# A change to a kernel

A Trainium2 kernel in Tile. Each change is traced through the code before it is run; then its result is given, and at the end why.

## The inputs

From the reference program:

~~~python
D_MODEL = 1024
BATCH = 1
SEQ = 512
DEPTH = 1
RWKV_HEADS = 4
RWKV_HEAD_DIM = 64
RWKV_WIDTH = RWKV_HEADS * RWKV_HEAD_DIM
DECAY_LORA = 64
AAA_LORA = 64
GATE_LORA = 128
RWKV_LN_EPS = 64e-5
FOX_HEADS = 4
FOX_HEAD_DIM = 64
FOX_WIDTH = FOX_HEADS * FOX_HEAD_DIM
MLA_HEADS = 4
QK_NOPE_DIM = 128
QK_ROPE_DIM = 64
V_HEAD_DIM = 128
Q_LORA_RANK = 384
KV_LORA_RANK = 256
MLA_WIDTH = MLA_HEADS * V_HEAD_DIM
ROPE_THETA = 10000.0
N_BRANCHES = 3
D_FF = 4 * D_MODEL
Q_BLOCK = 128
NORM_EPS = 1e-6
MASK_VALUE = -1e30
RWKV_COLS = 3 * RWKV_WIDTH + DECAY_LORA + AAA_LORA + GATE_LORA
FOX_COLS = 3 * FOX_WIDTH + FOX_HEADS
MLA_COLS = Q_LORA_RANK + KV_LORA_RANK + QK_ROPE_DIM
GATE_COLS = N_BRANCHES * D_MODEL
IN_COLS = RWKV_COLS + FOX_COLS + MLA_COLS + GATE_COLS
kernel_name = 'hybrid_rwkv7_fox_mla_gated_decoder'
_first_inputs = setup_inputs
~~~

The reference program's inputs, by name, type and shape:

~~~text
x: float32 [1, 512, 1024]
c: float32 [1, 1024]
positions: int32 [1, 512]
w_in: float32 [1, 1024, 5572]
mu_shift: float32 [1, 1024]
w0: float32 [1, 256]
w_decay_up: float32 [1, 64, 256]
a0: float32 [1, 256]
w_aaa_up: float32 [1, 64, 256]
w_gate_up: float32 [1, 128, 256]
k_k: float32 [1, 256]
k_a: float32 [1, 256]
r_k: float32 [1, 4, 64]
ln_x_g: float32 [1, 256]
ln_x_b: float32 [1, 256]
b_forget: float32 [1, 4]
q_norm_g: float32 [1, 384]
w_q_up: float32 [1, 384, 768]
kv_norm_g: float32 [1, 256]
w_kv_up: float32 [1, 256, 1024]
w_branch_a: float32 [1, 256, 1024]
w_branch_b: float32 [1, 256, 1024]
w_branch_c: float32 [1, 512, 1024]
w_out: float32 [1, 1024, 1024]
w_mod: float32 [1, 1024, 6144]
b_mod: float32 [1, 6144]
norm_mix_pre: float32 [1, 1024]
norm_mix_post: float32 [1, 1024]
norm_ffn_pre: float32 [1, 1024]
norm_ffn_post: float32 [1, 1024]
w_ffn_up: float32 [1, 1024, 4096]
w_ffn_down: float32 [1, 4096, 1024]
~~~

## The kernel

This version passes the check below. Parts that the changes do not touch are left out, as marked.

~~~python
import math
from contextlib import ExitStack
import numpy as np
import concourse.bacc as bacc
import concourse.bass as bass
import concourse.tile as tile
from concourse import mybir
from concourse.bass_utils import run_bass_kernel_spmd
from concourse.masks import make_identity
F32 = mybir.dt.float32
F32R = mybir.dt.float32r
BF16 = mybir.dt.bfloat16
# ... lines 13 to 19 left out
P = 128
S = 512
NT = S // P
D = 1024
NB = D // P
# ... lines 25 to 28 left out
MLA_SCALE = 192 ** -0.5
# ... lines 30 to 32 left out
FFN_GROUPS = (13, 13, 6)
HALF_F = 6
HC = 16
WARM = 6
# ... lines 37 to 43 stand in the diff
def _layout(fields):
    at, spans = 0, {}
    for name, n in fields:
        spans[name] = (at, n)
# ... lines 48 to 59 left out
def _two_pi_parts():
    rest, parts = 2.0 * math.pi, []
    for _ in range(3):
# ... lines 63 to 66 left out
class Builder:
    def __init__(self, nc, tc, a, out, taps=None):
        self.nc, self.tc, self.a, self.out, self.taps = nc, tc, a, out, taps or {}
    def tap(self, name, ap):
        if name in self.taps:
            self.nc.sync.dma_start(self.taps[name], ap)
    def col(self, name, i=0, n=1):
        return self.cols[:, COLS[name][0] + i:COLS[name][0] + i + n]
    def cst(self, name):
        at, n = CST[name]
        return self.cstt[:, at:at + n]
    def sml(self, name, n=1):
        return self.sm.tile([P, n], F32, tag="sm", name=name)
    def hilo(self, hi, lo, src, scale=None):
        nc = self.nc
        if scale is None:
            nc.scalar.activation(hi, src, AF.Copy)
            nc.vector.tensor_tensor(lo, src, hi.bitcast(F32), ALU.subtract)
        else:
            nc.scalar.activation(hi, src, AF.Copy, scale=scale)
            nc.vector.scalar_tensor_tensor(lo, src, scale, hi.bitcast(F32), ALU.mult, ALU.subtract)
    def stream(self, src, piece, pool=None, step=None):
        nc, pool = self.nc, pool or self.wp
        total = src.shape[1]
        step = step or max(piece, (1024 // piece) * piece)
        for at in range(0, total, step):
            n = min(step, total - at)
            raw = self.wp.tile([P, n], F32, tag="wr", name="wraw", bufs=3)
            nc.sync.dma_start(raw, src[:, at:at + n])
            for b in range(0, n, piece):
                m = min(piece, n - b)
                hi = pool.tile([P, m], F32R, tag="wh", name="whi")
                lo = pool.tile([P, m], F32R, tag="wl", name="wlo")
                self.hilo(hi, lo, raw[:, b:b + m])
                yield hi, lo
# ... lines 102 to 104 left out
        mm(out, lhs[0], rhs[1], start=False, stop=False)
        mm(out, lhs[1], rhs[0], start=False, stop=stop)
    def block(self, ps, w, h, kbs, cols=slice(0, S), at=0):
        n = len(kbs)
# ... lines 109 to 129 stand in the diff
            enter = ctx.enter_context
            self.cp = enter(tc.tile_pool(name="cp", bufs=1))
            self.sm = enter(tc.tile_pool(name="sm", bufs=24))
            self.wp = enter(tc.tile_pool(name="wp", bufs=2))
# ... lines 134 to 139 left out
            self.ident = cp.tile([P, P], F32, name="ident")
            make_identity(nc, self.ident)
            self.ones = cp.tile([P, P], F32, name="ones")
            nc.vector.memset(self.ones, 1.0)
            self.eps = cp.tile([P, 1], F32, name="eps")
            nc.vector.memset(self.eps, EPS)
# ... lines 146 to 151 left out
    def conditioning(self, pool):
# ... lines 153 to 155 left out
        th = pool.tile([P, D], F32, name="th")
        nc.scalar.activation(th, self.crow, AF.Tanh, scale=0.5)
# ... lines 158 to 161 left out
        self.nc.vector.scalar_tensor_tensor(w, w, 0.5, self.crow, ALU.mult, ALU.mult, accum_out=dst)
    def mod_col_pool(self, dst, w):
        self.nc.gpsimd.tensor_tensor(w, w, self.crow, ALU.mult)
        self.nc.scalar.activation(w, w, AF.Copy, scale=0.5, accum_out=dst)
    def mod_stream(self):
        for n, (i, d) in enumerate((i, d) for i in (2, 3, 4, 5) for d in range(NB)):
# ... lines 168 to 174 stand in the diff
            yield
    def some_mods(self, n):
        for _ in range(n):
            next(self.modgen, None)
    def finish_mods(self):
        nc = self.nc
        for _ in self.modgen:
            pass
        for i, g in ((2, "gpost"), (5, "fpost")):
            nc.vector.tensor_tensor(self.mod[i], self.mod[i], self.col(f"b{i}", 0, NB), ALU.add)
            nc.vector.tensor_tensor(self.mod[i], self.mod[i], self.col(g, 0, NB), ALU.mult)
        b3 = self.sml("b3", NB)
        nc.vector.tensor_scalar(b3, self.col("b3", 0, NB), 1.0, None, ALU.add)
        nc.vector.tensor_tensor(self.mod[3], self.mod[3], b3, ALU.add)
        nc.vector.tensor_tensor(self.mod[3], self.mod[3], self.col("fpre", 0, NB), ALU.mult)
        nc.vector.tensor_tensor(self.mod[4], self.mod[4], self.col("b4", 0, NB), ALU.add)
        self.gain_rows = {}
        for i in (2, 5):
            ps = self.prw.tile([P, S], F32, tag="rw", name="prow")
            nc.tensor.transpose(ps[0:NB, 0:P], self.mod[i], self.ident)
# ... lines 195 to 198 left out
            self.gain_rows[i] = dst.rearrange("d p -> (d p)")[None, :].broadcast_to([P, D])
    def rope_tables(self, pool):
# ... lines 201 to 208 left out
        nc.vector.tensor_tensor(ang, posf[:, :, None].broadcast_to(shp),
                                self.col("invf", 0, 32)[:, None, :].broadcast_to(shp), ALU.mult)
# ... lines 211 to 222 left out
    def mixer(self):
        nc, tc, a = self.nc, self.tc, self.a
        right = lambda name, **kw: tc.tile_pool(name=name, bufs=1, side="right", reuse_waits="tile", **kw)
        psum = lambda name, bufs: tc.tile_pool(name=name, bufs=bufs, space=PSUM, reuse_waits="tile")
        with ExitStack() as yst:
            with ExitStack() as ps0:
                pz = ps0.enter_context(psum("pz", 7))
# ... lines 230 to 232 left out
                zps = self.startup(pz, pm)
# ... lines 234 to 238 left out
                self.attn_inputs(pz, zps)
            with ExitStack() as ps1:
# ... lines 241 to 247 left out
                with psum("pry", 5) as self.prw, right("bp") as self.bp:
# ... lines 249 to 252 left out
                    with tc.tile_pool(name="wa", bufs=2) as self.wap:
# ... lines 254 to 256 left out
    def fill(self, us):
        self.credit += us
        while self.credit > 0 and self.fillers and self.fillers[0][0] <= self.step:
            self.credit -= next(self.fillers[0][1], None) or self.drop()
        self.credit = min(self.credit, 0.0)
    def drop(self):
        self.fillers.pop(0)
        return 0.0
    def finish(self, steps):
        while any(s is steps for _, s in self.fillers):
            next(self.fillers[0][1], None) or self.drop()
    def pieces(self, jobs):
        for src, piece in jobs:
            yield from self.stream(src, piece)
# ... lines 271 to 273 left out
    def block_steps(self, ps, w, h, kbs, at=0):
        for i, kb in enumerate(kbs):
            sl = slice(at + i * P, at + (i + 1) * P)
            self.mm3(ps, (w[0][:, sl], w[1][:, sl]), (h[0][kb], h[1][kb]), i == 0, i == len(kbs) - 1)
            if i < len(kbs) - 1:
                yield MM3
    def acct(self):
        return self.acc.tile([P, S], F32, tag="acc", name="acc")
    def startup(self, pz, pm):
        nc, tc, a = self.nc, self.tc, self.a
        with tc.tile_pool(name="sp", bufs=1, side="right") as sp:
# ... lines 285 to 291 left out
            bc = pm.tile([P, S], F32, tag="m", name="bc")
            warm = sp.tile([P, S], F32, name="warm")
            nc.gpsimd.memset(warm, 0.0)
            for i in range(WARM):
                nc.tensor.matmul(bc, self.ones, warm, start=True, stop=True)
            ssum = sp.tile([P, S], F32, name="ssum")
            nc.scalar.activation(ssum, x[0], AF.Square)
            for d in range(1, NB):
                sq = sp.tile([P, S], F32, tag="sq", name="sq", bufs=2)
                nc.scalar.activation(sq, x[d], AF.Square)
# ... lines 302 to 308 stand in the diff
                wm = sp.tile([P, 2, D], F32, tag="wm", name="wm", bufs=3)
                nc.sync.dma_start(wm, a["wmod"][:, d, 0:2, :])
                if d == 2:
                    nc.sync.dma_start(self.cstt, a["cst"])
                raw = self.wp.tile([P, 896], F32, tag="wr", name="wraw", bufs=3)
# ... lines 314 to 318 left out
                nc.vector.scalar_tensor_tensor(A, acc[0], b1[:, d:d + 1], self.col("gpre", d), ALU.add, ALU.mult)
                nc.vector.tensor_tensor(B, acc[1], self.col("b1", d), ALU.add)
                t = sp.tile([P, S], F32, tag="ht", name="ht", bufs=2)
                nc.vector.scalar_tensor_tensor(t, x[d], A, bc, ALU.mult, ALU.mult)
                hi = self.hp.tile([P, S], F32R, tag="h", name=f"hh{d}")
                lo = self.hp.tile([P, S], F32R, tag="h", name=f"hl{d}")
                nc.scalar.activation(hi, t, AF.Identity, bias=B)
# ... lines 326 to 328 left out
                whi = self.wp.tile([P, 896], F32R, tag="wh", name="whi")
                wlo = self.wp.tile([P, 896], F32R, tag="wl", name="wlo")
                self.hilo(whi, wlo, raw)
                for i in range(7):
                    sl = slice(i * P, (i + 1) * P)
                    self.mm3(zps[i], (whi[:, sl], wlo[:, sl]), (hi, lo), d == 0, d == NB - 1)
            self.tap("hhi0", self.h[0][0].bitcast(F32))
        return zps
    def attn_inputs(self, pz, zps):
        nc, a, ap = self.nc, self.a, self.ap
        wk = lambda name: ap.tile([P, S], F32, tag="wk", name=name, bufs=5)
        self.wk = wk
        h = self.h
        lraw = [ap.tile([P, 3, S], F32, tag="pth", name="lraw", bufs=2) for _ in range(2)]
        lat = [lraw[i // 3][:, i % 3] for i in range(5)]
        for i in range(5):
            nc.scalar.activation(lat[i], zps[i], AF.Copy)
        self.qk = lambda name: ap.tile([P, S], F32R, tag="qk", name=name, bufs=12)
# ... lines 347 to 353 left out
        self.fv = [[self.vt(f"fv{q}{i}") for i in range(2)] for q in "hl"]
        self.kpe = ap.tile([P, NT, 64], F32, name="kpe")
        self.lf = ap.tile([P, NT, 4], F32, name="lf")
        pn = [pz.tile([P, NCG], F32, tag="z", name=f"n{t}") for t in range(NT)]
        self.lat = [None] * 5
        norms = [self.lat_norm(pz, lat, at, n, g) for at, n, g in ((0, 3, "qg"), (3, 2, "kvg"))]
        kb = 0
        for whi, wlo in self.stream(a["wn"], NCG):
            for t in range(NT):
                sl = slice(t * P, (t + 1) * P)
                self.mm3(pn[t], (h[0][kb][:, sl], h[1][kb][:, sl]), (whi, wlo), kb == 0, kb == NB - 1)
            kb += 1
            self.some_mods(MODS_N)
            if kb in (2, 3):
# ... lines 368 to 373 stand in the diff
        for t in range(NT):
            vl = slice((t % 2) * 256, (t % 2) * 256 + 256)
            self.hilo(self.fv[0][t // 2][:, vl], self.fv[1][t // 2][:, vl], pn[t][:, 0:256])
        self.log_forget()
        gen = self.stream(a["wz"][:, 0:2 * D], D)
        for i, (dst, name, sc) in enumerate(((self.fq, "fq1", 0.125), (self.fk, "fk1", None))):
            ps = pz.tile([P, S], F32, tag="z", name="zz")
            self.block(ps, next(gen), h, range(NB))
            if i == 0:
                self.feed = self.pieces(self.attn_weights())
# ... lines 384 to 395 stand in the diff
        s = wk("ssum")
        nc.scalar.activation(s, lat[at], AF.Square)
        for i in range(1, n):
# ... lines 399 to 410 stand in the diff
            hi = ap.tile([P, S], F32R, name=f"lath{at + i}")
            lo = ap.tile([P, S], F32R, name=f"latl{at + i}")
            self.hilo(hi, lo, t)
            self.lat[at + i] = (hi, lo)
    def log_forget(self):
        nc, wk = self.nc, self.wk
# ... lines 417 to 428 left out
        self.lfx = wk("lfx").rearrange("p (t g c) -> p t g c", t=NT, g=4)
        nc.gpsimd.memset(self.lfx, 0.0)
        nc.vector.tensor_copy(self.lfx[:, :, :, 0:4], self.lf[:, :, None, :].broadcast_to([P, NT, 4, 4]))
        self.cmaskr = self.cp.tile([P, P], F32R, name="cmaskr")
        nc.gpsimd.tensor_copy(self.cmaskr, self.cst("cmask"))
        self.identr = self.cp.tile([P, P], F32R, name="identr")
        nc.gpsimd.tensor_copy(self.identr, self.ident)
        self.cq = self.qk("cq")
        self.ck = wk("ck")
        nc.gpsimd.memset(self.ck, 1.0)
        nc.gpsimd.tensor_copy(self.cq, self.ck)
    def forget_cumsum(self, pz):
        nc, cq, ck = self.nc, self.cq, self.ck
        pc = pz.tile([P, S], F32, tag="z", name="pcum")
# ... lines 443 to 446 left out
        chi = self.wk("chi").bitcast(F32R)
# ... lines 448 to 451 left out
        nc.vector.tensor_tensor(ck[96:128], chi[96:128].bitcast(F32), pc[96:128], ALU.subtract)
    def attn_weights(self):
        a = self.a
# ... lines 455 to 475 stand in the diff
            if hd < 8:
                if j == 0:
                    if hd >= 4:
# ... lines 479 to 484 stand in the diff
            self.fill(FILL_A)
            hd, j = divmod(k - 1, NT)
            if 0 <= hd < 8:
# ... lines 488 to 493 stand in the diff
        ap = self.ap
        logits, scale, vof, dst, rows = head()
        pt = [ap.tile([P, 4 * PTS + P], F32R, tag="pt" + q, name="pt" + q, bufs=2) for q in "hl"]
        return dict(logits=logits, scale=scale, vof=vof, dst=dst, rows=rows, pt=pt, p=[None] * NT)
    def softmax(self, st, j):
        nc, n, scale = self.nc, (j + 1) * P, st["scale"]
        ps = self.psc.tile([P, S], F32, tag="sc", name="sc")
        st["logits"](j, ps[:, 0:n])
        nb, den, rden = self.sml("nb"), self.sml("den"), self.sml("rden")
        nc.vector.tensor_reduce(nb, ps[:, 0:n], AX.X, ALU.max, negate=True)
        if scale != 1.0:
            nc.vector.tensor_scalar(nb, nb, scale, None, ALU.mult)
        p = self.wk("p")
        nc.scalar.activation(p[:, 0:n], ps[:, 0:n], AF.Exp, bias=nb, scale=scale, accum_out=den)
# ... lines 508 to 510 left out
    def transposes(self, st, j):
        nc, p = self.nc, st["p"][j]
        tp = self.pat.tile([P, NT, P], F32, tag="tp", name="tp")
        for kb in range(j + 1):
            nc.tensor.transpose(tp[:, kb, :], p[:, kb * P:(kb + 1) * P], self.ident)
        at = j * P if j < 2 else (j + 1) * P - PTS
        off = slice(0, P) if j < 2 else slice(PTS - P, PTS)
# ... lines 518 to 520 left out
    def attend(self, st):
        pt = st["pt"]
        pv = self.pat.tile([P, S], F32, tag="pv", name="pv")
        for kb in range(NT):
            sl = slice(kb * PTS + kb * P, kb * PTS + S)
            self.mm3(pv[:, kb * P:], st["vof"](kb), (pt[0][:, sl], pt[1][:, sl]), kb == 0, kb == NT - 1)
# ... lines 527 to 531 left out
    def fox_head(self, hd):
        def start():
            nc, cq, ck, identr, cmaskr = self.nc, self.cq, self.ck, self.identr, self.cmaskr
            if hd == 0:
                self.next_y()
            rows = slice((hd % 2) * 64, (hd % 2) * 64 + 64)
            q, k = self.fq[hd // 2], self.fk[hd // 2]
            ckh = self.qk("ckh")
            nc.vector.tensor_scalar(ckh, ck, self.col("sel", hd), None, ALU.mult)
            def logits(j, ps):
                n, ql = (j + 1) * P, slice(j * P, (j + 1) * P)
                self.mm3(ps, (q[0][rows, ql], q[1][rows, ql]), (k[0][rows, 0:n], k[1][rows, 0:n]), True, False)
                nc.tensor.matmul(ps, cq[:, ql], ckh[:, 0:n], start=False, stop=False)
                nc.tensor.matmul(ps[:, j * P:n], identr, cmaskr, start=False, stop=True)
            half = slice((hd // 2) * P, (hd // 2) * P + P)
            vof = lambda kb: tuple(f[kb // 2][:, (kb % 2) * 256:][:, half] for f in self.fv)
            return logits, 1.0, vof, hd // 2, rows
        return start
    def mla_prep(self):
        nc, a, ap, wk = self.nc, self.a, self.ap, self.wk
        def rope(src, t, nh, dst):
            c = self.cos[:, t, None, None, :].broadcast_to([P, nh, 2, 32])
            s = self.sin[:, t, None, None, :].broadcast_to([P, nh, 2, 32])
            tt = wk("rope").rearrange("p (x h two f) -> p x h two f", x=2, h=4, two=2)
            t1, t2 = tt[:, 0, 0:nh], tt[:, 1, 0:nh]
            v = src.rearrange("p (h two f) -> p h two f", h=nh, two=2)
            d = dst.rearrange("p (h two f) -> p h two f", h=nh, two=2)
            nc.vector.tensor_tensor(t1, v, c, ALU.mult)
# ... lines 560 to 565 stand in the diff
        wqr = self.weight()
        self.qr = qr = ap.tile([P, NT, 256], F32, name="qr")
        for t in range(NT):
            tl = slice(t * P, (t + 1) * P)
            ps = self.acct()
            for kb in range(3):
                wl = slice(kb * 256, kb * 256 + 256)
                self.mm3(ps[:, 0:256], (self.lat[kb][0][:, tl], self.lat[kb][1][:, tl]),
                         (wqr[0][:, wl], wqr[1][:, wl]), kb == 0, kb == 2)
            rope(ps[:, 0:256], t, 4, qr[:, t])
            yield 1.5 * MM3
        pk = self.prw.tile([P, S], F32, tag="rw", name="pk")
        for t in range(NT):
            nc.tensor.transpose(pk[0:64, t * P:(t + 1) * P], kr[:, t], self.ident)
# ... lines 580 to 585 stand in the diff
            tl = slice(t * P, (t + 1) * P)
            ps = self.acct()
            for kb in range(2):
                wl = slice(kb * S, kb * S + S)
                self.mm3(ps, (self.lat[3 + kb][0][:, tl], self.lat[3 + kb][1][:, tl]),
# ... lines 591 to 597 stand in the diff
        pq = self.prw.tile([P, S], F32, tag="rw", name="pq")
        for t in range(NT):
            nc.tensor.transpose(pq[0:64, t * P:(t + 1) * P], qr[:, t, hd * 64:hd * 64 + 64], self.ident)
        q1, q2 = self.qk("q1"), self.qk("q2")
# ... lines 602 to 604 left out
        yield 0.45
        qn, kn = (self.qk("qnh"), self.qk("qnl")), (self.qk("knh"), self.qk("knl"))
        for dst, kbs, at in ((qn, range(0, 3), 0), (kn, range(3, 5), 384)):
            ps = self.acct()
            yield from self.block_steps(ps, w, lath, kbs, at=at)
            self.hilo(*dst, ps)
            self.mq[hd] = qn, kn, q1, q2
# ... lines 612 to 618 stand in the diff
            def logits(j, ps):
                n, ql = (j + 1) * P, slice(j * P, (j + 1) * P)
                self.mm3(ps, (qn[0][:, ql], qn[1][:, ql]), (kn[0][:, 0:n], kn[1][:, 0:n]), True, False)
                nc.tensor.matmul(ps, q1[:, ql], k1[:, 0:n], start=False, stop=False)
# ... lines 623 to 629 stand in the diff
        ps = self.acct()
        yield from self.block_steps(ps, self.weight(), h, range(NB))
        if i % 2 == 0:
            z = self.pair("zr", f"zr{i}")
            self.zr += [z[:, 0:S], z[:, S:2 * S]]
        z = self.zr[i]
        nc.scalar.activation(z, ps, AF.Copy, scale=self.omu[:, i:i + 1])
        nc.vector.scalar_tensor_tensor(z[:, 1:S], ps[:, 0:S - 1], self.col("mu", i), z[:, 1:S], ALU.mult, ALU.add)
        if i == 0:
            self.tap("zr0", self.zr[0])
        yield MM3
    def rwkv(self):
        nc, tc, a = self.nc, self.tc, self.a
        with tc.tile_pool(name="rw", bufs=1, reuse_waits="tile") as rw:
            self.psum = lambda name: self.prw.tile([P, S], F32, tag="rw", name=name)
            T = lambda name, shape=(P, S), pool=rw: pool.tile(list(shape), F32, name=name)
# ... lines 646 to 658 left out
            self.fillers += [(0, self.merge_bc(d)) for d in range(NB)]
            with tc.tile_pool(name="rwa", bufs=1, reuse_waits="tile") as pool:
# ... lines 661 to 664 left out
            with tc.tile_pool(name="rwb", bufs=1, reuse_waits="tile") as pool:
                self.rwkv_inverse(pool)
                self.rwkv_merge()
            with tc.tile_pool(name="rwc", bufs=1, reuse_waits="tile") as pool:
                self.rwkv_out(pool)
                while self.fillers:
                    next(self.fillers[0][1], None) or self.drop()
    def rwkv_prep(self, pool):
        nc, psum, fill = self.nc, self.psum, self.fill
        AR, KH, BH, VN, BN, KN, AW = self.AR, self.KH, self.BH, self.VN, self.BN, self.KN, self.AW
# ... lines 675 to 677 left out
        ident = self.ident
        by_chunk = lambda x: x.rearrange("p (c t) -> p c t", c=NT)
        mm = nc.tensor.matmul
        def turned(src, dst):
            ps = psum("ptr")
            for c in range(NT):
                nc.tensor.transpose(ps[:, c * P:(c + 1) * P], src(c), ident)
            if len(dst.shape) == 3:
# ... lines 686 to 694 left out
        nc.vector.tensor_scalar(ha0, self.col("a0", 0, 2), 0.5, None, ALU.mult)
        lam = pool.tile([P, NT, 256], F32, name="lam")
        kk, av = [None] * 2, [None] * 2
        for p in range(2):
            kk[p] = W("kk")
            nc.scalar.activation(kk[p], k[p], AF.Square, scale=self.col("k_k", p))
        fill(FILL_P[0])
# ... lines 702 to 756 left out
    def rwkv_inverse(self, pool):
# ... lines 758 to 784 left out
        def values(i):
# ... lines 786 to 816 left out
    def rwkv_merge(self):
        nc, AW, ident, psum, fill = self.nc, self.AW, self.ident, self.psum, self.fill
# ... lines 819 to 868 left out
    def rwkv_out(self, pool):
        nc, psum, fill = self.nc, self.psum, self.fill
        AR, KH, BH, VN, BN, KN, AW = self.AR, self.KH, self.BH, self.VN, self.BN, self.KN, self.AW
        mm = nc.tensor.matmul
        at = lambda p, c, hh: p * 8 + c * 2 + hh
# ... lines 874 to 893 left out
        for c in range(NT - 1):
            for p in range(2):
                pz = self.prw.tile([P, 64], F32, tag="rw", name="pz")
# ... lines 897 to 912 left out
        q, py = [None] * 8, [None] * 8
# ... lines 914 to 956 left out
        std, rc = self.sml("ystd", 16), self.sml("yrc", 16)
        nc.scalar.activation(std, yvar, AF.Sqrt, bias=self.lneps, scale=1.0 / 64)
# ... lines 959 to 962 left out
        for p in range(2):
            k = slice(p * 8, p * 8 + 8)
            bc = lambda v: v[:, k, None].broadcast_to([P, 8, 64])
# ... lines 966 to 975 left out
            pair = tuple(self.bp.tile([P, S], F32R, name=f"ya{q}{p}") for q in "hl")
            self.hilo(*pair, y)
            self.y_a.append(pair)
        self.tap("ya0", self.y_a[0][0].bitcast(F32))
    def gate(self, w):
        ps = self.acct()
        yield from self.block_steps(ps, w, self.h, range(NB))
        g = self.bp.tile([P, S], F32, tag="g", name="g", bufs=3)
        self.nc.scalar.activation(g, ps, AF.Tanh, scale=0.5)
        return g
    def merge_start(self):
        pairs = []
        for i, y in enumerate(self.y):
            pair = tuple(self.bp.tile([P, S], F32R, name=f"ybc{q}{i}") for q in "hl")
# ... lines 990 to 993 left out
    def merge_bc(self, d):
        nc, bp = self.nc, self.bp
        gb = yield from self.gate(self.weight())
        yield MM3
        gc = yield from self.gate(self.weight())
        yield MM3
# ... lines 1000 to 1004 left out
        ps = self.acct()
        yield from self.block_steps(ps, w, self.ybc, range(0, 2))
        nc.vector.scalar_tensor_tensor(m, gb, 1.0, ps, ALU.add, ALU.mult)
        yield MM3
        ps = self.acct()
        yield from self.block_steps(ps, w, self.ybc, range(2, 6), at=256)
        nc.vector.scalar_tensor_tensor(gc, gc, 1.0, ps, ALU.add, ALU.mult)
        nc.gpsimd.tensor_tensor(m, m, gc, ALU.add)
        yield MM3
    def merge_a(self):
# ... lines 1015 to 1018 left out
        wog = self.stream(a["wo"][:, 0:WO_EARLY].rearrange("p k n -> p (k n)"), D, self.wo1)
        for d in range(NB):
            (wa,) = self.stream(a["wga"][:, d, 0:D], D)
            (w,) = self.stream(a["wga"][:, d, D:D + 256], 256, self.wap)
            ps = self.acct()
            self.block(ps, wa, self.h, range(NB))
            ga = self.bp.tile([P, S], F32, tag="g", name="g", bufs=3)
            nc.scalar.activation(ga, ps, AF.Tanh, scale=0.5)
            ps = self.acct()
# ... lines 1028 to 1037 left out
        self.tap("mg0", self.merged[0][0].bitcast(F32))
    def tail(self, mpst):
        nc, tc, a = self.nc, self.tc, self.a
        with ExitStack() as st:
            enter = st.enter_context
            right = lambda name, bufs=1: enter(tc.tile_pool(name=name, bufs=bufs, side="right"))
            acc = enter(tc.tile_pool(name="pac2", bufs=6, space=PSUM))
            ptp = enter(tc.tile_pool(name="ptp", bufs=2, space=PSUM))
            acct = lambda: acc.tile([P, S], F32, tag="acc", name="acc")
            xp = right("xp")
            x = [xp.tile([P, D], F32, name=f"x{t}") for t in range(NT)]
            wk = lambda name: xp.tile([P, S], F32, tag="wk", name=name, bufs=3)
            nh = [slice(0, S), slice(S, D)]
# ... lines 1051 to 1057 stand in the diff
                else:
                    ss = sums
                nc.scalar.activation(std, ss, AF.Sqrt, bias=self.eps, scale=1.0 / D)
                nc.vector.reciprocal(rc, std)
                return rc
            def mixer_out(t, ps):
# ... lines 1064 to 1070 stand in the diff
                    eng = nc.gpsimd if n == 0 else nc.vector
                    eng.tensor_tensor(x[t][:, nh[n]], x[t][:, nh[n]], z, ALU.add)
# ... lines 1073 to 1079 stand in the diff
                    tp = ptp.tile([P, S], F32, tag="tp", name="xtp")
                    for i in range(4):
                        nc.tensor.transpose(tp[:, tl[i]], xn[:, tl[i]], self.ident)
                    for i in range(4):
# ... lines 1084 to 1090 left out
            with tc.tile_pool(name="wo", bufs=NB - WO_EARLY, side="right") as wop:
                wgen = self.stream(a["wo"][:, WO_EARLY:].rearrange("p k n -> p (k n)"), D, wop)
# ... lines 1093 to 1101 left out
                def product(ps, t, n, kb):
                    m = self.merged
                    self.mm3(ps, (m[0][kb][:, tl[t]], m[1][kb][:, tl[t]]), (wo[kb][0][:, nh[n]], wo[kb][1][:, nh[n]]),
                             kb == 0, kb == NB - 1)
                ps = [[acct() for n in range(2)] for t in range(2)]
                for kb in range(NB):
                    load()
                    for t in range(2):
                        for n in range(2):
                            product(ps[t][n], t, n, kb)
                for t in range(2):
                    mixer_out(t, ps[t])
                for t in range(2, NT):
                    ps = [acct() for n in range(2)]
                    for n in range(2):
                        for kb in range(NB):
                            product(ps[n], t, n, kb)
                    mixer_out(t, ps)
            mpst.close()
            self.tap("h2", h2[0][0].bitcast(F32))
            up = enter(tc.tile_pool(name="up", bufs=max(FFN_GROUPS)))
            wq = right("wq", bufs=4)
            yop = right("yop")
            y = [yop.tile([P, D], F32, name=f"yo{t}") for t in range(NT)]
            gain = xp.tile([P, D], F32, tag="gain", name="gain2")
            nc.sync.dma_start(gain, self.gain_rows[5])
            wus = lambda f: next(self.stream(a["wu"][:, f * D:(f + 1) * D], D, self.wp if f < 2 else wq))
            def act(ps, uh, ul, cols):
                n = cols.stop - cols.start
                r, uu = up.tile([P, S], F32, tag="r", name="r", bufs=2), up.tile([P, S], F32, tag="uu", name="uu", bufs=2)
# ... lines 1132 to 1136 left out
            def utile():
                return tuple(up.tile([P, S], F32R, tag="u" + q, name="u" + q) for q in "hl")
            f0 = 0
            for g, nf in enumerate(FFN_GROUPS):
                us = []
                early = HALF_F if g == 0 else 0
                if early:
                    us = [utile() for _ in range(early)]
                    ws = [wus(f) for f in range(early)]
                    for hf in range(2):
                        cols = slice(hf * 256, hf * 256 + 256)
                        for f in range(early):
                            ps = acct()[:, 0:256]
                            self.block(ps, ws[f], h2, range(NB), cols)
                            act(ps, *us[f], cols)
                for f in range(f0 + early, f0 + nf):
                    u = utile()
                    ps = acct()
                    self.block(ps, wus(f), h2, range(NB))
                    act(ps, *u, slice(0, S))
                    us.append(u)
                if g < len(FFN_GROUPS) - 1:
                    for n in range(2):
                        ps = [acct() for t in range(NT)]
                        gen = self.stream(a["wd"][:, n, f0:f0 + nf].rearrange("p f c -> p (f c)"), D, wq)
                        for f in range(nf):
                            if f % 2 == 0:
                                w = next(gen)
                            wl = slice((f % 2) * S, (f % 2) * S + S)
# ... lines 1166 to 1173 left out
                else:
                    ws = [next(self.stream(a["wdl"][:, f, :], D, wq if f < 4 else self.wp)) for f in range(nf)]
                    for t in range(NT):
                        sums = self.sml("sums3", 2)
                        for n in range(2):
                            ps = acct()
                            for f in range(nf):
                                self.mm3(ps, (us[f][0][:, tl[t]], us[f][1][:, tl[t]]),
                                         (ws[f][0][:, nh[n]], ws[f][1][:, nh[n]]), f == 0, f == nf - 1)
# ... lines 1183 to 1189 stand in the diff
                            nc.vector.tensor_tensor(yt, yt, x[t][:, nh[n]], ALU.add)
                            nc.sync.dma_start(self.out[t, :, nh[n]], yt)
                f0 += nf
def build(nc, tc, a, out, taps=None):
# ... lines 1194 to 1198 left out
        at, n = CST[name]
# ... lines 1200 to 1213 left out
def layout(x, c, positions, w_in, mu_shift, w0, w_decay_up, a0, w_aaa_up, w_gate_up, k_k, k_a, r_k, ln_x_g, ln_x_b,
# ... lines 1215 to 1221 left out
    ins["x"] = c_(arr(x)[0].reshape(NT, P, D))
    ins["xT"] = c_(arr(x)[0].T.reshape(NB, P, S).transpose(1, 0, 2))
    ins["crow"] = c_(np.tile(arr(c).reshape(1, D), (P, 1)))
    ins["pos"] = c_(arr(positions)[0].reshape(NT, P).T)
    bm = arr(b_mod)[0].reshape(6, D)
# ... lines 1227 to 1237 left out
    wm = arr(w_mod)[0].reshape(D, 6, NB, P)[:, list(order)]
# ... lines 1239 to 1251 left out
    g = [tb(wi, r(gates + i * D, gates + (i + 1) * D)).reshape(P, NB, D) for i in range(3)]
    br = [tb(arr(w)[0], r(0, D)) for w in (w_branch_a, w_branch_b, w_branch_c)]
# ... lines 1254 to 1263 left out
    wk = arr(w_kv_up)[0].reshape(2, P, 4, 256)
# ... lines 1265 to 1285 left out
~~~

## The check

Each version is built for the chip and then run in the instruction-level simulator with its race detector on. The run must end, and the outputs must be finite and agree with the reference within bounds. A version can fail by a data race, a semaphore race, a deadlock, NaN or inf, wrong values, a read of memory that it has not written, or a refusal by the build. The simulator fills memory that was never written with NaN and refuses most reads of bytes that still belong to an earlier tile. Tile gives a tile its slot at its first write; tiles of one tag take their slots in the order in which the code first writes them, while other ready work may be reordered; a deadlock over slots is found when the kernel is built.

## Change 1, to the kernel above

~~~diff
--- before.py
+++ after.py
@@ -37,7 +37,7 @@
 MM3 = 0.64
 WO_EARLY = 3
 MODS_N, MODS_Z, MODS_A, MODS_DVE = 1, 3, 1, 14
-FILL_A = 2.1
+FILL_0, FILL_A = 4.0, 2.1
 FILL_P = (3.0, 6.0, 4.0, 4.0)
 FILL_U, FILL_X, FILL_M = 0.64, 48.0, 1.5
 FILL_Z, FILL_O, FILL_Q, FILL_L, FILL_L2 = 1.0, 0.6, 0.6, 2.0, 2.0
@@ -109,21 +109,18 @@
         for i, kb in enumerate(kbs):
             sl = slice(at + i * P, at + (i + 1) * P)
             self.mm3(ps, (w[0][:, sl], w[1][:, sl]), (h[0][kb][:, cols], h[1][kb][:, cols]), i == 0, i == n - 1)
-    def rstd_bc(self, bc, ssum, n, scale):
-        nc, nt = self.nc, n // P
-        for t in range(nt):
-            nc.tensor.matmul(bc[:, t:t + 1], ssum[:, t * P:(t + 1) * P], self.ones[:, 0:1], start=True, stop=True)
-        diag = self.rstd_diag(bc, n, scale)
-        nc.tensor.matmul(bc[:, 0:n], self.ones, diag, start=True, stop=True)
-    def rstd_diag(self, sums, n, scale):
-        nc, nt = self.nc, n // P
+    def rstd(self, sums, scale):
+        nc, nt = self.nc, sums.shape[1]
         std, rc = self.sml("std", nt), self.sml("rc", nt)
-        nc.scalar.activation(std, sums[:, 0:nt], AF.Sqrt, bias=self.eps, scale=scale)
+        nc.scalar.activation(std, sums, AF.Sqrt, bias=self.eps, scale=scale)
         nc.vector.reciprocal(rc, std)
-        diag = self.sm.tile([P, nt, P], F32, tag="diag", name="diag", bufs=1)
-        nc.vector.tensor_tensor(diag, self.ident[:, None, :].broadcast_to([P, nt, P]),
-                                rc[:, :, None].broadcast_to([P, nt, P]), ALU.mult)
-        return diag.rearrange("p t k -> p (t k)")
+        return rc
+    def spread(self, out, col):
+        nt = col.shape[1]
+        shape = [P, nt, P]
+        self.nc.vector.tensor_tensor(out.rearrange("p (t k) -> p t k", t=nt), self.ident[:, None, :].broadcast_to(shape),
+                                     col[:, :, None].broadcast_to(shape), ALU.mult)
+        return out
     def build(self):
         nc, tc, a = self.nc, self.tc, self.a
         with ExitStack() as ctx:
@@ -168,7 +165,7 @@
             raw = self.pair("zr", "wm")
             self.nc.sync.dma_start(raw, self.a["wmod"][:, d, i, :])
             dst = self.mod[i][:, d:d + 1]
-            if n >= MODS_DVE:
+            if n >= 8 and n % 4:
                 self.mod_col_pool(dst, raw)
             else:
                 self.mod_col(dst, raw)
@@ -302,7 +299,10 @@
                 nc.vector.tensor_tensor(ssum, ssum, sq, ALU.add)
             b1 = self.sml("b1", NB)
             nc.vector.tensor_scalar(b1, self.col("b0", 0, NB), 1.0, None, ALU.add)
-            self.rstd_bc(bc, ssum, S, 1.0 / D)
+            for t in range(NT):
+                nc.tensor.matmul(bc[:, t:t + 1], ssum[:, t * P:(t + 1) * P], self.ones[:, 0:1], start=True, stop=True)
+            diag = self.spread(ssum, self.rstd(bc[:, 0:NT], 1.0 / D))
+            nc.tensor.matmul(bc, self.ones, diag, start=True, stop=True)
             self.h = ([], [])
             zps = [pz.tile([P, S], F32, tag="z", name=f"z{i}") for i in range(7)]
             for d in range(NB):
@@ -368,6 +368,7 @@
                 next(norms[kb - 2])
             if kb in (6, 7):
                 next(norms[kb - 6])
+        self.norms = norms
         for t in range(NT):
             nc.vector.tensor_tensor(self.lf[:, t, :], pn[t][:, 320:324], self.col("bf", 0, 4), ALU.add)
             nc.scalar.activation(self.kpe[:, t, :], pn[t][:, 256:320], AF.Copy)
@@ -384,12 +385,9 @@
                 self.ahead = None
             dst[1] = (self.qk(name + "h"), self.qk(name + "l"))
             self.hilo(*dst[1], ps, sc)
-            for _ in norms[i]:
-                pass
             self.some_mods(MODS_Z)
         self.weight()
         self.forget_cumsum(pz)
-        self.tap("lat0", self.lat[0][0].bitcast(F32))
     def lat_norm(self, pz, lat, at, n, g):
         nc, ap, wk = self.nc, self.ap, self.wk
         sq = wk("sq")
@@ -399,12 +397,13 @@
             nc.scalar.activation(sq, lat[at + i], AF.Square)
             nc.vector.tensor_tensor(s, s, sq, ALU.add)
         yield
-        bc = pz.tile([P, S], F32, tag="z", name="latbc")
+        sums = pz.tile([P, S], F32, tag="z", name="latsum")
         for t in range(NT):
-            nc.tensor.matmul(bc[:, t:t + 1], s[:, t * P:(t + 1) * P], self.ones[:, 0:1], start=True, stop=True)
-        diag = self.rstd_diag(bc, S, 1.0 / (n * P))
+            nc.tensor.matmul(sums[:, t:t + 1], s[:, t * P:(t + 1) * P], self.ones[:, 0:1], start=True, stop=True)
+        rc = self.rstd(sums[:, 0:NT], 1.0 / (n * P))
         yield
-        nc.tensor.matmul(bc, self.ones, diag, start=True, stop=True)
+        bc = self.acct()
+        nc.tensor.matmul(bc, self.ones, self.spread(wk("diag"), rc), start=True, stop=True)
         for i in range(n):
             t = lat[at + i]
             nc.vector.scalar_tensor_tensor(t, t, self.col(g, i), bc, ALU.mult, ALU.mult)
@@ -455,21 +454,22 @@
         z = lambda i: (a["wz"][:, (2 + i) * D:(3 + i) * D], D)
         up = lambda i: (a["wqk"][:, i * 640:(i + 1) * 640], 640)
         bc = [x for d in range(NB) for x in ((a["wgb"][:, d, 0:2 * D], D), (a["wgb"][:, d, 2 * D:], 768))]
-        return [z(0), z(1), z(2), (a["wqr"], 768), (a["wv"], D), up(0), z(3), up(1), z(4), up(2), z(5), up(3),
+        return [z(0), z(1), z(2), (a["wqr"], 768), up(0), z(3), up(1), (a["wv"], D), z(4), up(2), z(5), up(3),
                 z(6), z(7)] + bc
     def attention(self):
         nc = self.nc
         self.omu = self.cp.tile([P, 8], F32, name="omu")
         nc.vector.tensor_scalar(self.omu, self.col("mu", 0, 8), -1.0, 1.0, ALU.mult, ALU.add)
         z = [self.z_steps(i) for i in range(8)]
-        prep = self.mla_prep()
+        prep, values = self.mla_prep(), self.mla_values()
         up = [self.mla_up(i) for i in range(4)]
         self.mq = [None] * 4
-        self.fillers = [(0, z[0]), (0, z[1]), (0, z[2]), (0, prep), (12, up[0]), (0, z[3]), (16, up[1]), (0, z[4]),
-                        (20, up[2]), (0, z[5]), (24, up[3]), (0, z[6]), (0, z[7])]
+        self.fillers = [(0, z[0]), (0, z[1]), (0, z[2]), (0, prep), (12, up[0]), (0, z[3]), (16, up[1]),
+                        (17, values), (0, z[4]), (20, up[2]), (0, z[5]), (24, up[3]), (0, z[6]), (0, z[7])]
         self.credit, self.step = 0.0, 0
         heads = [self.fox_head(i) for i in range(4)] + [self.mla_head(i) for i in range(4)]
         state = [None] * 8
+        self.fill(FILL_0)
         for k in range(8 * NT + 2):
             self.step = k
             hd, j = divmod(k, NT)
@@ -479,6 +479,11 @@
                         self.finish(up[hd - 4])
                     state[hd] = self.head_start(heads[hd])
                 self.softmax(state[hd], j)
+                if k == 0:
+                    for norm in self.norms:
+                        for _ in norm:
+                            pass
+                    self.fill(FILL_0)
                 self.some_mods(MODS_A)
                 if k == 22:
                     self.finish_mods()
@@ -488,6 +493,8 @@
                 self.transposes(state[hd], j)
             hd, j = divmod(k - 2, NT)
             if hd >= 0 and j == NT - 1:
+                if hd == 4:
+                    self.finish(values)
                 self.attend(state[hd])
         self.finish(z[6])
     def head_start(self, head):
@@ -560,6 +567,7 @@
             nc.vector.tensor_tensor(t2, v, s, ALU.mult)
             nc.vector.tensor_tensor(d[:, :, 0], t1[:, :, 0], t2[:, :, 1], ALU.subtract)
             nc.vector.tensor_tensor(d[:, :, 1], t2[:, :, 0], t1[:, :, 1], ALU.add)
+        self.lath = ([x[0] for x in self.lat], [x[1] for x in self.lat])
         kr = ap.tile([P, NT, 64], F32, name="kr")
         for t in range(NT):
             rope(self.kpe[:, t, :], t, 1, kr[:, t])
@@ -580,6 +588,8 @@
         self.k1 = k1 = ap.tile([P, S], F32R, name="k1")
         nc.scalar.activation(k1[0:64], pk[0:64], AF.Copy)
         nc.vector.tensor_tensor(k1[64:128], pk[0:64], k1[0:64].bitcast(F32), ALU.subtract)
+    def mla_values(self):
+        nc = self.nc
         wv = self.weight()
         self.mv = mv = [[self.vt(f"mv{q}{t}") for t in range(NT)] for q in "hl"]
         for t in range(NT):
@@ -591,7 +601,6 @@
                          (wv[0][:, wl], wv[1][:, wl]), kb == 0, kb == 1)
             self.hilo(mv[0][t], mv[1][t], ps)
             yield 2 * MM3
-        self.lath = ([x[0] for x in self.lat], [x[1] for x in self.lat])
     def mla_up(self, hd):
         nc, qr = self.nc, self.qr
         w, lath = self.weight(), self.lath
@@ -612,7 +621,7 @@
             yield MM3
     def mla_head(self, hd):
         def start():
-            nc, k1, mv, identr, cmaskr = self.nc, self.k1, self.mv, self.identr, self.cmaskr
+            nc, k1, identr, cmaskr = self.nc, self.k1, self.identr, self.cmaskr
             if hd % 2 == 0:
                 self.next_y()
             qn, kn, q1, q2 = self.mq[hd]
@@ -623,7 +632,7 @@
                 nc.tensor.matmul(ps, q2[0:64, ql], k1[0:64, 0:n], start=False, stop=False)
                 nc.tensor.matmul(ps[:, j * P:n], identr, cmaskr, start=False, stop=True)
             hl = slice(hd * P, hd * P + P)
-            return logits, MLA_SCALE, lambda kb: (mv[0][kb][:, hl], mv[1][kb][:, hl]), 2 + hd, slice(0, P)
+            return logits, MLA_SCALE, lambda kb: (self.mv[0][kb][:, hl], self.mv[1][kb][:, hl]), 2 + hd, slice(0, P)
         return start
     def z_steps(self, i):
         nc, h = self.nc, self.h
@@ -1051,7 +1060,7 @@
             tl = [slice(t * P, (t + 1) * P) for t in range(NT)]
             gain = xp.tile([P, D], F32, tag="gain", name="gain")
             h2 = [[self.hp.tile([P, S], F32R, tag="h", name=f"g{q}{d}") for d in range(NB)] for q in range(2)]
-            def rstd(sums, n):
+            def row_rstd(sums, n):
                 ss, std, rc = self.sml("ss"), self.sml("std"), self.sml("rc")
                 if n > 1:
                     nc.vector.tensor_tensor(ss, sums[:, 0:1], sums[:, 1:2], ALU.add)
@@ -1064,7 +1073,7 @@
                 sums = self.sml("sums", 2)
                 for n in range(2):
                     nc.scalar.activation(wk("sq"), ps[n], AF.Square, accum_out=sums[:, n:n + 1])
-                rc = rstd(sums, 2)
+                rc = row_rstd(sums, 2)
                 for n in range(2):
                     z = wk("z")
                     nc.vector.scalar_tensor_tensor(z, ps[n], rc, gain[:, nh[n]], ALU.mult, ALU.mult)
@@ -1073,7 +1082,7 @@
                 sums = self.sml("sums2", 2)
                 for n in range(2):
                     nc.scalar.activation(wk("sq2"), x[t][:, nh[n]], AF.Square, accum_out=sums[:, n:n + 1])
-                rc = rstd(sums, 2)
+                rc = row_rstd(sums, 2)
                 for n in range(2):
                     xn = wk("xn")
                     nc.scalar.activation(xn, x[t][:, nh[n]], AF.Copy, scale=rc)
@@ -1183,7 +1192,7 @@
                             yt = y[t][:, nh[n]]
                             nc.vector.tensor_tensor(yt, ps, yt, ALU.add)
                             nc.scalar.activation(wk("sq3"), yt, AF.Square, accum_out=sums[:, n:n + 1])
-                        rc = rstd(sums, 2)
+                        rc = row_rstd(sums, 2)
                         for n in range(2):
                             yt = y[t][:, nh[n]]
                             nc.vector.scalar_tensor_tensor(yt, yt, rc, gain[:, nh[n]], ALU.mult, ALU.mult)
~~~

### Trace

1. Hunks in order.
- `FILL_0` added beside `FILL_A`.
- `rstd_bc`/`rstd_diag` become `rstd` (sm tag) and `spread`, which writes a caller's buffer. The `diag` tag goes.
- `mod_stream`: Pool/ACT path for `n >= 8 and n % 4`.
- `startup`: `spread` overwrites `ssum`; `bc` bank.
- `attn_inputs`: `self.norms` kept, the drain of `norms[i]` and a tap go.
- `lat_norm`: sums in `pz`, broadcast in an `acc` tile, diagonal in a `wk` tile.
- Feed order and fillers: `wv` after `up(1)`; new `mla_values`; two `FILL_0` fills; norms drained at k = 0; `finish(values)` before head 4's `attend`.
- `self.lath` set at the start of `mla_prep`; `mla_head` reads `self.mv` lazily.
- `tail`: inner `rstd` renamed `row_rstd`, three calls.

2. `rstd(bc[:, 0:NT], 1.0 / D)`: `sums.shape[1]` is 4, so `std` and `rc` are [128, 4]. ScalarE reads PSUM and writes SBUF; VectorE takes the reciprocal in SBUF. `spread` views `out` [128, 512] as [128, 4, 128] and writes ident[p, k] * rc[p, t]. Ones-transposed times that gives rc[k, t] at column t*128+k, as before. The inputs of `spread` and of the matmul are F32 in SBUF at partition 0.

3. In startup, does overwriting `ssum` harm the four matmuls that read it? They write `bc[:, 0:4]`, `rstd` reads those columns, `spread` needs `rc`. So the overwrite follows all four reads by data, and Tile tracks the write-after-read too. The last matmul rewrites `bc` whole with `start=True`, after the Sqrt has read it. Its operands are `self.ones` and the returned `ssum`. No stale value.

4. Is a mod column computed differently? The old path ran Pool from n = 14. Calls: 8 at MODS_N (n = 0..7), 6 at MODS_Z (n = 8..13), then one per k (n = 14 at k = 0, n = 31 at k = 17). Now 9, 10, 11, 13 move to Pool, and 16, 20, 24, 28 move back to DVE. `mod_col_pool` multiplies by `crow`, then scales by 0.5 with `accum_out=dst`; `mod_col` does the same in one instruction. Pool touches only `w` and `crow` in SBUF, so the Trainium skill's rule that GpSimd cannot access PSUM is kept. Each n writes its own column. `finish_mods` at k = 22 comes after n = 31.

5. The norm generators. First `next` at kb 2 and 3: squares and sums in `wk` tiles. Second at kb 6 and 7: `latsum` from `pz`, four one-column matmuls, `rc`, yield. The third part runs at k = 0, after `ps0` has closed `pz`. Does it touch `pz`? After the second yield it uses `self.acct()`, `wk("diag")`, `rc`, `lat`, `g`: no. `sums` is last read by the Sqrt before that yield. `pz` demand falls: `latsum` dies sooner than the old `latbc`.

6. Does `rc` survive? It is an "sm" tile of 24 slots, live from kb 6 until k = 0. Printed allocations between: the other norm's pair, and `nb`, `den`, `rden` of the first softmax. Those left out in `log_forget` are not counted, but 24 live ones would be needed to block, and a live tile's slot is not handed on.

7. `lat` lives in `lraw`, tag "pth", bufs 2, the same tag as `pt` in `head_start`. Now `lraw` stays live until k = 0. Does head 0's `pth` tile wait on a norm that comes later? For its `pt` tiles, `head_start` at k = 0 only calls `tile()`. The first possible printed writer is `transposes`, entered with `k - 1 >= 0`, so at k = 1 (its copy lines are left out). The drain `for norm in self.norms` sits at k = 0, before it in code order. Head 0 then takes the slot of a finished `lraw`, and head 1, at k = 5, another. No cycle: the norms need nothing from `transposes`.

8. The `wk` tag has 5 slots. At k = 0: `ck` (live until `ckh` of head 3 at k = 12), `p` of k = 0, and one `diag` at a time or both. `lfx` and `chi` are last read in `forget_cumsum`, which precedes. That is at most four at this point, and each diag dies at its matmul, which needs `rc` and an `acc` slot.

9. The `acc` slot: `z0` may be mid-accumulation. First fill: credit 4.0 minus 0.64 per step gives -0.48 after 7 steps, so z0's eighth block is still due when the norms call `acct()` twice. If only one buffer exists, the first `bc` waits for z0's tile. z0's last block needs `h` and its weight, nothing from the norms, but it comes after them in code order. Accumulation groups stay in separate tiles, and live PSUM tiles do not share a bank, so `start=True` on `bc` does not clear z0's bits. The number of `acc` buffers is not printed; the norms need one beside z0's.

10. Can `mla_prep` run before `self.lat` is filled? Its `self.lath` line would index None. Before the drain only 7 steps of z0 ran; prep is fourth in `fillers`, after 24 z steps. After the drain, 3.52 credit carries z0's end and part of z1. So all five `lat` entries exist, and `lath` is set before `mla_up`.

11. Feed against consumption. Feed: z0 z1 z2 wqr up0 z3 up1 wv z4 up2 z5 up3 z6 z7. Fillers: z0 z1 z2 prep up0 z3 up1 values z4 up2 z5 up3 z6 z7. Each takes one `weight()` on its first step, one generator at a time and only from the front (`self.fillers[0][1]`), `finish` included. Widths agree: `wv` is read at kb*512 for kb 0, 1, within 1024. The body of `weight` is left out, but the sequence matches in order.

12. `self.mv` readers: the lambda runs only in `attend`. Head 4's `attend` is at k - 2 = 19, so k = 21, and `finish(values)` stands just before it. If values ended earlier, `any(...)` is False and nothing happens. `mla_head.start` at k = 16 reads `self.k1`; `finish(up[0])` there drains prep first. `mla_prep` now ends after `k1` without a yield, so `next` gives None and `drop()` returns 0.0.

13. The qk tag, 12 slots: up0 at step 12 or later, up1 at 16, gates unchanged. At k = 12: fq1, fk1 (4), cq, ckh, plus 6 from up0 makes 12. At k = 16 the fox tiles have had their last logits at k = 15, leaving 6 + 6. It fits. `mv` tiles are allocated later than before, at step 17, with head 3's `attend` at the end of k = 17 not depending on them, so any wait on `vt` resolves.

14. "zr" pairs: z4 needs step 17 or later (values gate), z6 step 24 or later, after `finish_mods` at k = 22. At most three persistent pairs sit beside pending `wm` loads, and four must fit anyway. Space: the 2 KiB `diag` slot goes and nothing is added.

15. Names: `row_rstd` is defined and called three times in `tail`. `fill` needs `credit` and `step`, both set on the line before the first `FILL_0`. `self.omu` is written earlier.

16. No fault found. The riskiest new access is the late read of `lat` in the shared "pth" slots, closed by the drain at k = 0 ahead of `transposes` at k = 1. What remains uncertain is the slot counts in left-out lines. The forecast is a pass.

Verdict before the run: it passes the check (chance of passing: 87 in 100).

### Result

The version passed the check.

## Why change 1 passed

A near version deadlocked:

~~~text
DeadlockException: Deadlock detected!
Tile ckh_1500 (needed by I-1501, InstTensorScalarPtr from kernel.py::540) is waiting for a slot of tag 'qk' of pool 'ap' (bufs=12); all of that tag's slots are held by ckh_1084, ckh_1331, ckh_936, cq_778, fk0h_538, fk0l_539, fk1h_859, fk1l_860, fq0h_536, fq0l_537, fq1h_813, fq1l_814.
Tile pth_938 (needed by I-1006, InstActivation from kernel.py::519) is waiting for a slot of tag 'pth' (without tag= or offset=, a tile's tag is its name) of pool 'ap' (bufs=2); all of that tag's slots are held by lraw_529, lraw_530.
[cut]
~~~

From that version to this one (the hunks that bear on the fault; 7 others are left out):

~~~diff
--- before.py
+++ after.py
@@ -480,4 +480,9 @@
                     state[hd] = self.head_start(heads[hd])
                 self.softmax(state[hd], j)
+                if k == 0:
+                    for norm in self.norms:
+                        for _ in norm:
+                            pass
+                    self.fill(FILL_0)
                 self.some_mods(MODS_A)
                 if k == 22:
@@ -561,8 +568,5 @@
             nc.vector.tensor_tensor(d[:, :, 0], t1[:, :, 0], t2[:, :, 1], ALU.subtract)
             nc.vector.tensor_tensor(d[:, :, 1], t2[:, :, 0], t1[:, :, 1], ALU.add)
-        for norm in self.norms:
-            for _ in norm:
-                pass
-            yield 1.5 * MM3
+        self.lath = ([x[0] for x in self.lat], [x[1] for x in self.lat])
         kr = ap.tile([P, NT, 64], F32, name="kr")
         for t in range(NT):
~~~

The easiest place to break was the shared tag: `lraw` is made with `tag="pth"`, two slots, the same tag as `pt`. Its tiles stay live until the norms finish. What keeps this right is `for norm in self.norms:` under `if k == 0:`, ahead of the first `transposes` at k = 1.

The near version drained the norms inside `mla_prep`, the fourth filler, behind 24 steps of z0, z1 and z2. If the left-out hunks leave the filler order and the first `FILL_0` fill as here, counting credit with `FILL_0` and `FILL_A` gives 13 z steps issued by the end of the k = 1 fill, and prep starts only in the k = 5 fill. Head 0's `pth` is needed at k = 1. The message shows this wait: `pth_938`, needed by I-1006, waits while both slots are held by `lraw_529` and `lraw_530`.

The return edge is likely the one-slot `tp` tag with the code order of the PE: head 0's next `transposes` wait for the `tp` tile that the copy into `pth_938` still has to read, and the norms' broadcast matmul stands behind them. The message is cut, so that edge is not shown. `ckh_1500` waiting with three older `ckh` held likely follows from the stalled heads.

The rule comes from the stated Tile order and the message: tiles of one tag are first written in code order, so the last readers of the old holders must not depend on work behind the waiting tile. Before the change, `for _ in norms[i]:` in `attn_inputs` protected this. The near version got no program, so nothing reaches a chip.

The trace in hindsight. The forecast was right, and step 7 decided it: it names the "pth" sharing and the drain ahead of k = 1, which is where the near version fails.

One detail of step 15 is false, without effect: `credit` and `step` are not set on the line before the first `self.fill(FILL_0)`; the `heads` and `state` lines stand between. Recounted: 4.0 less 7 times 0.64 is -0.48; 3.52 credit then issues 6 steps; head 4's `attend` falls at k = 21; the qk count at k = 12 is 4 + 1 + 1 + 6 = 12.

Steps 6, 8, 9, 11, 13 and 14 lean on left-out lines: `log_forget`, the `acc` buffers, `weight`, `vt` and `pair`. The pass settles those doubts for the build and the simulator only.

To carry over. When the last reads of a tile move later, into a generator run as filler, find every other tile of its tag and check that those reads are issued before the first write of the tile that needs its slot. Check also that they need no slot of another tag held by work waiting behind that tile.
